# A change to a kernel

A Trainium2 kernel in raw Bass. Each change is traced through the code before it is run; then its result is given, and at the end why.

## The inputs

From the reference program:

~~~python
D_MODEL = 1024
BATCH = 1
SEQ = 256
DEPTH = 2
PLE_DIM = 256
DIFF_HEADS = 8
DIFF_HEAD_DIM = 64
DIFF_V_DIM = 2 * DIFF_HEAD_DIM
MLA_HEADS = 8
MLA_Q_RANK = 384
MLA_KV_RANK = 256
MLA_NOPE_DIM = 64
MLA_ROPE_DIM = 32
MLA_V_DIM = 64
ROPE_THETA = 10000.0
REL_BUCKETS = 32
REL_MAX_DIST = 128
DENSE_FF = 2816
N_EXPERTS = 8
TOP_K = 2
EXPERT_FF = 3584
EXPERT_BLOCK = 128
Q_BLOCK = 128
EPS = 1e-5
DEEPNORM_ALPHA = (2.0 * DEPTH) ** 0.25
DEEPNORM_BETA = (8.0 * DEPTH) ** -0.25
N_DENSE = (DEPTH + 1) // 2
N_MOE = DEPTH // 2
DIFF_Q_COLS = DIFF_HEADS * 2 * DIFF_HEAD_DIM
DIFF_K_COLS = DIFF_HEADS * 2 * DIFF_HEAD_DIM
DIFF_V_COLS = DIFF_HEADS * DIFF_V_DIM
GATE_COLS = 2 * D_MODEL
IN_SIZES = (DIFF_Q_COLS, DIFF_K_COLS, DIFF_V_COLS, MLA_Q_RANK, MLA_KV_RANK, MLA_ROPE_DIM, GATE_COLS)
IN_SPLIT_IDX = [sum(IN_SIZES[:j + 1]) for j in range(len(IN_SIZES) - 1)]
IN_COLS = sum(IN_SIZES)
GRID_W = 64
EPS_2 = 1e-6
A_HEADS = 8
A_KV_HEADS = 2
A_HEAD_DIM = 64
A_BLOCK = 128
def setup_inputs(seed=0):
    out = dict(first_inputs(seed))
    for name, value in second_inputs(seed + 1).items():
        if name != "x":
            out[name + "_2"] = value
    return out
def setup_inputs(seed=0):
    import zlib
    import numpy as np
    out = dict(_drawn_inputs(seed))
    spreads = {}
    factors = {'b_gate': 4.847,
     'diff_subln_g': 3.43,
     'mla_q_norm_g': 4.995,
     'mla_kv_norm_g': 7.088,
     'q_norm_g_2': 8.0,
     'k_norm_g_2': 8.0}
    for name, (base, spread) in spreads.items():
        noise = np.random.default_rng([zlib.crc32(name.encode()), seed]).standard_normal(out[name].shape)
        drawn = base * np.exp(spread * noise) if base else spread * noise
        out[name] = jnp.asarray(drawn.astype(out[name].dtype))
    for name, factor in factors.items():
        out[name] = (out[name] * factor).astype(out[name].dtype)
    return out
~~~

## The kernel

This version passes the check below. Parts that the changes do not touch are left out, as marked.

~~~python
import math
from contextlib import ExitStack
from dataclasses import dataclass
import concourse.bass as bass
from concourse import mybir
from concourse.alu_op_type import AluOpType as ALU
F32 = mybir.dt.float32
F32R = mybir.dt.float32r
I32 = mybir.dt.int32
I16 = mybir.dt.int16
ACT = mybir.ActivationFunctionType
AX = mybir.AxisListType
# ... lines 13 to 16 left out
AHEAD = 2
# ... lines 18 to 22 left out
JOINT = {("wo", 0, 1): "m0", ("wo", 1, 1): "m1", ("wo2", 0, 1): "f20", ("wo2", 1, 1): "f21", ("dn", 0, 1): "n1",
# ... lines 24 to 27 left out
THIRD = 344
# ... lines 29 to 42 left out
class Counts:
    def __init__(self, new):
        self.new, self.sems, self.n, self.known, self.found = new, {}, {}, None, {}
    def up(self, name, *keys, by=1):
        if name not in self.sems:
            self.sems[name] = self.new(name)
        self.n[name] = self.n.get(name, 0) + by
# ... lines 50 to 58 left out
class Memory:
    def __init__(self, nc, ctx):
# ... lines 61 to 64 left out
        self.ps = [ctx.enter_context(nc.psum_tensor(f"ps{i}", [128, 1024], F32)) for i in range(4)]
# ... lines 66 to 69 left out
        self.xT = hl("xT", [128, 8, 256], ctx, "right")
        self.ident = t("ident", [128, 128])
# ... lines 72 to 81 left out
    def first(self, t, hl, c):
        self.bias, self.cmask = t("bias", [128, 8, 384], F32, c), t("cmask", [128, 384], F32, c)
        self.cos, self.sin = t("cos", [128, 2, 16], F32, c), t("sin", [128, 2, 16], F32, c)
        self.lamb, self.lq = t("lamb", [128, 2], F32, c), t("lq", [128, 4, 64], F32, c)
# ... lines 86 to 189 left out
    def grid(self, t, hl, c):
# ... lines 191 to 193 left out
        with ExitStack() as c1:
# ... lines 195 to 199 left out
            self.cv.append(self.cin[1][:, :, 2:258])
# ... lines 201 to 209 left out
        self.S = [t(f"S{k}", [128, 2, 4, 64], F32, c) for k in range(2)]
# ... lines 211 to 217 left out
class Gemm:
    def __init__(self, stage, x, W, form, kt, n0, w, needs=()):
        self.stage, self.x, self.form, self.kt, self.n0, self.w, self.needs = stage, x, form, kt, n0, w, needs
        self.split = self.fresh = self.early = None
        if form == "b":
            self.units = [(W, 0, kt, n0 + c, min(256, w - c)) for c in range(0, w, 256)]
        elif form == "m":
            self.units = [(W, k, 2, n0, w) for k in range(0, kt, 2)]
        else:
            self.units = [(W, k, min(4, kt - k), n0, w) for k in range(0, kt, 4)]
class Plan:
    def __init__(self, a, m, lead=True):
        self.a, self.m, self.slot, self.gemms, self.order = a, m, {}, {}, []
        for i in range(2):
            self.mixer(i)
            self.ffn(i)
        for l in range(2):
            self.mixer2(l)
            self.ffn2(l)
        self.units, self.unit, self.end, self.whole, self.before = [], {}, [], [], []
        held, hold = set(JOINT.values()), 0
        for step in self.order:
            late = step[0] in ("ln", "rms", "out") and step[1] in held
            if step[0] == "u":
                self.unit[step[1:]] = len(self.units)
                self.whole.append(self.gemms[step[1]].form == "m")
                self.units.append(self.gemms[step[1]].units[step[2]])
                late = step[1] in JOINT and step[2] == len(self.gemms[step[1]].units) - 1
            if step[0] == "u" and step[1][0] == "zb" and step[1][2] == 1:
                hold = 1 + step[2]
            elif step[0] in ("kq", "qkT"):
                hold = 1 if step[0] == "kq" else 0
            self.end.append(len(self.units) + (step[0] == "soon") - late - hold - AHEAD * (step[0] == "embed"))
        for u in range(len(self.units)):
            v = u - NHL
            while v >= 0 and self.whole[v]:
                v -= NHL
            self.before.append(v)
        self.last = self.order.index(("u", ("e2", 7), 13))
        self.next_block = self.unit[("e2", 7), 13] + 1
        self.split = {g.split for g in self.gemms.values()} | {"m0", "m1"}
    def gemm(self, key, *args):
        self.gemms[key] = Gemm(*args)
        return [("u", key, j) for j in range(len(self.gemms[key].units))]
    def mixer(self, i):
        a, m = self.a, self.m
        W = a["w_in"][i]
        xt = [("xT", f"{'xf'[i]}0", 1)]
        job = []
        for nm, n0 in (("q", 0), ("k", 1024)):
            for cb in range(2):
                job += self.gemm((nm, i, cb), "qkv", m.xT, W, "b", 8, n0 + 512 * cb, 512, xt)
        for cb in range(2):
            job += self.gemm(("v", i, cb), "qkv", m.xT, W, "a", 8, 2048 + 512 * cb, 512, xt)
        o = self.order
        far, bias = lambda *n: [("far", k) for k in n], lambda *n: [("bias", k) for k in n]
        cq = self.gemm(("cq", i), "mla", m.xT, W, "a", 8, 3072, 384, xt)
        ck = self.gemm(("ck", i), "mla", m.xT, W, "a", 8, 3456, 288, xt)
# ... lines 276 to 279 left out
        if i == 1:
            self.gemms["cq", i].split = "f0"
        else:
            self.gemms["q", 0, 0].fresh = "x0"
# ... lines 284 to 308 left out
        for cb in (2, 3, 0, 1):
            job += self.gemm(("g", i, cb), "gate", m.xT, W, "a", 8, 3744 + 512 * cb, 512, xt)
# ... lines 311 to 331 left out
        self.gemms["bd", i, 0].early = True
# ... lines 333 to 338 left out
    def ffn(self, i):
        a, m, o = self.a, self.m, self.order
        xt = [("xT", f"m{i}", 1)]
        pg, pp = [], []
        for cb in range(2):
            if i == 0:
                pg.append(self.gemm(("pg", i, cb), "ple", m.xT, a["w_ple_gate"][i], "a", 8, 512 * cb, 512, xt))
# ... lines 346 to 348 left out
        if i == 0:
            o += pg[0] + pg[1]
            for cb in range(6):
                for nm, W in (("w1", a["dense_w1"][0]), ("w3", a["dense_w3"][0])):
                    o += self.gemm((nm, cb), "ffn", m.xT, W, "b", 8, 512 * cb, min(512, 2816 - 512 * cb), xt)
# ... lines 354 to 356 left out
        else:
            W = a["w_route_gate"]
            pr = [self.gemm(("pr", c), "route", m.xT, W, "a", 8, THIRD * c, THIRD, xt) for c in range(3)]
# ... lines 360 to 384 left out
    def mixer2(self, l):
        a, m, o = self.a, self.m, self.order
        W = a["w_in_2"][l]
        o += [("rms", f"n{l}")]
        xt = [("xT", f"n{l}", 1)]
        din = []
        for j in range(3):
            din.append(self.gemm(("dc", l, j), "conv", m.xT, W, "b", 8, 768 + 512 * j, 512, xt))
        zb = [self.gemm(("zb", l, k), "conv", m.xT, W, "a", 8, 2304 + 272 * k, 272, xt) for k in range(2)]
        job = []
        for col in range(4):
            job += self.gemm(("gm", l, col), "gate", m.xT, W, "a", 8, 2848 + 512 * col, 512, xt)
        o += [("cstart", l)]
        o += self.gemm(("qa", l), "grid", m.xT, W, "a", 8, 0, 512, xt)
        self.gemms["qa", l].split = f"n{l}"
        o += self.gemm(("ka", l), "grid", m.xT, W, "a", 8, 512, 256, xt)
# ... lines 401 to 403 left out
        oat = [self.gemm(("oat", l, cb), "gate", m.oaT2, a["w_o_attn_2"][l], "a", 4, 512 * cb, 512, [("obT2", l)])
# ... lines 405 to 411 left out
        o += [u[13], ("qks", l, 1)] + tap(2, 3) + [gp[3]] + tap(2, 4) + [("beta", l, 2), ("sig", l, 2), ("silu", l, 2), ("qkn", l)]
        o += [zb[1][0], ("obT2", l), zb[1][1], ("ctr", l, 2), ("dd", l)]
        self.delta(l, oat[0] + oat[1] + job[6:])
        for cb in range(2):
            o += self.gemm(("od", l, cb), "merge2", m.obT3, a["w_o_dn_2"][l], "a", 4, 512 * cb, 512, [("odT", l)])
        o += [("mdT", l, 0), ("mdT", l, 1)]
        for cb in range(2):
            o += self.gemm(("wo2", l, cb), "merge2", m.mT2, a["w_out_2"][l], "a", 8, 512 * cb, 512,
                           [("mdT", l, 0), ("mdT", l, 1)])
    def delta(self, l, fill):
        o = self.order
        o += [("kq", l, 0), ("kq", l, 1)]
        for t in range(2):
            o += [("de", l, t, 0), ("de", l, t, 1), ("gram", l, t)]
        o += [("qkT", l, 0, 0), ("qkT", l, 0, 1)] + fill[0:1] + [("qkT", l, 1, 0), ("qkT", l, 1, 1)]
        o += [("M0", l, 0, d) for d in range(2)]
        for step in range(2):
            K = [(l, step, d) for d in range(2)]
            o += [("t0",) + k for k in K]
            for k in range(1, 6):
                scan = step == 1 and k < 3
                o += [("lq", k) + c for c in K]
                if scan:
                    o += [("s1", l, 0, k - 1)]
                if k in (3, 4):
                    o += [("kd",) + K[k - 3]]
                if k == 5:
                    o += [("dr",) + c for c in K]
                o += [("lu", k) + c for c in K]
                if scan:
                    o += [("s2", l, 0, k - 1)]
# ... lines 443 to 446 left out
            if step == 0:
                o += [("M0", l, 1, d) for d in range(2)]
# ... lines 449 to 451 left out
    def ffn2(self, l):
        a, m, o = self.a, self.m, self.order
        o += [("rms", f"f2{l}"), ("fstart", l)]
        xt = [("xT", f"f2{l}", 1)]
        for cb in range(6):
            for k in range(2):
                o += self.gemm(("up", l, cb, k), "ffn2", m.xT, a["w_up_2"][l], "b", 8, 2816 * k + 512 * cb,
                               min(512, 2816 - 512 * cb), xt)
        self.gemms["up", l, 0, 0].fresh = f"f2{l}"
# ... lines 461 to 465 left out
class Engine:
# ... lines 467 to 476 left out
        _, step, d = K
# ... lines 478 to 482 left out
    def run(self):
        order, j = self.p.order, 0
        while j < len(order):
            if order[j][0] == "begin":
                n = j
                while order[n][0] != "finish":
                    n += 1
                self.experts(j + 1, n)
                j = n
            else:
                self.step(j)
            j += 1
    def step(self, j):
        self.j = j
        n = min(self.p.end[j] + AHEAD, len(self.p.units))
        if j <= self.last_held:
            n = min(n, self.p.next_block)
        self.ahead(n)
        self.do(self.p.order[j])
    def more(self):
        self.ahead(min(self.p.end[self.j] + 1 + AHEAD, len(self.p.units)))
    def ahead(self, n):
        while self.next_unit < n:
            self.weights(self.next_unit)
            self.next_unit += 1
    def weights(self, u):
        pass
    def experts(self, j0, j1):
        state = self.state()
        n = dict(self.c.n)
        with self.e.If(self.most > SLOTS):
            self.tiles = 2
            for j in range(j0, j1):
                self.step(j)
        self.restore(state)
# ... lines 518 to 526 left out
class Tensor(Engine):
    def __init__(self, k, e):
        super().__init__(k, e)
        self.n, self.open, self.free, self.opened = 0, set(), [(), (), (), ()], None
        self.used = [0, 0, 0, 0]
    def state(self):
        return super().state(), self.n, set(self.open), list(self.free), list(self.used)
    def restore(self, state):
        super().restore(state[0])
        self.n, self.open, self.free, self.used = state[1], set(state[2]), list(state[3]), list(state[4])
# ... lines 537 to 568 left out
    def do(self, step):
        what, a = step[0], step[1:]
        if what == "u":
            self.unit(*a)
        elif what == "embed":
            self.e.wait_ge(*self.at("ld", "ident"))
# ... lines 575 to 655 left out
        elif what in ("dd", "de", "kq", "gram", "qkT", "t0", "lq", "lu", "du", "s1", "s2"):
            self.delta(what, *a)
        elif what == "odT":
            self.e.wait_ge(*self.at("odn", a[0]))
            ps, src = self.fill(("odT",) + a, ("odT",) + a), self.m.odn[:, :, :, :].rearrange("p y h n -> p y (h n)")
            for y in range(2):
                for k in range(4):
                    ins = self.e.transpose(ps[:, y * 512 + k * 128:y * 512 + k * 128 + 128], src[:, y, k * 128:k * 128 + 128],
                                           self.m.ident[:, :])
# ... lines 665 to 672 left out
    def joint(self, g):
        G, n = self.p.gemms[g], len(self.p.gemms[g].units)
        if n == 2:
            self.fill(g, ("ev",) + g)
        ps, (xh, xl) = self.psum(*g), G.x
        for t in range(2):
            c = slice(t * 128, t * 128 + 128)
            for j in (n - 2, n - 1):
                u = self.p.unit[g, j]
                _, k0, kc, n0, w = self.p.units[u]
# ... lines 683 to 694 left out
    def unit(self, g, j):
        if g in JOINT and j >= len(self.p.gemms[g].units) - 2:
            if j == len(self.p.gemms[g].units) - 1:
                self.joint(g)
            return
        G, u = self.p.gemms[g], self.p.unit[g, j]
# ... lines 701 to 703 left out
        _, k0, kc, n0, w = self.p.units[u]
        (xh, xl), kt, last = G.x, G.kt, j == len(G.units) - 1
# ... lines 706 to 708 left out
        ps = self.psum(*g)
# ... lines 710 to 712 left out
        elif len(G.needs) == len(G.units):
# ... lines 714 to 722 left out
        if G.form == "b":
            for c in range(w // 128):
                o = (n0 - G.n0) // 128 + c
                s = slice(c * 128, c * 128 + 128)
                if j == 0 and c == 0 and G.fresh:
                    out = ps[:, o * 256:o * 256 + 256]
                    for h in range(2):
                        self.e.wait_ge(*self.at("hiT", "xT", G.fresh, 1, h))
# ... lines 731 to 733 left out
                    self.e.wait_ge(*self.at("xT", G.fresh, 1))
# ... lines 735 to 740 left out
        else:
# ... lines 742 to 754 left out
            for t in tiles:
                c = slice(t * 128, t * 128 + 128)
                if j == 0 and G.split:
                    if t == 1:
                        self.normed(G.split, 1)
                    self.e.wait_ge(*self.at("hiT", "xT", G.split, t, 0))
# ... lines 761 to 763 left out
                    self.e.wait_ge(*self.at("xT", G.split, t, 0))
# ... lines 765 to 767 left out
                if j == 1 and G.split:
                    self.e.wait_ge(*self.at("xT", G.split, t))
# ... lines 770 to 779 left out
    def turned(self, stage, src, key, k0, kc):
        ps = self.fill(key, key)
        for k in range(kc):
            for t in range(2):
                o = (k * 2 + t) * 128
                ins = self.e.transpose(ps[:, o:o + 128], src[:, t, (k0 + k) * 128:(k0 + k + 1) * 128],
                                       self.m.ident[:, :])
        ins.then_inc(*self.up("turned_" + stage, ("full",) + key))
    def normed(self, tag, t):
        if tag[0] == "n" or tag[0:2] == "f2":
            self.tile("ln", self.m.hrm, tag, t, ("rms", tag, t, 0), ("rms", tag, t, 1))
        elif tag != "f1":
            self.tile("ln", self.m.x, tag, t, *([("ld", "x", t)] * 2 if tag == "x0" else [("ln", tag, t, c) for c in range(2)]))
    def tile(self, stage, src, tag, t, *ready):
        ps = self.fill(("xT", tag, t), ("xT", tag, t))
        self.awake(ps, {("n0", 0): 8, ("f20", 1): 3, ("f21", 1): 3}.get((tag, t), 0))
        for c in range(2):
            self.e.wait_ge(*self.at(*ready[c]))
            for k in range(4 * c, 4 * c + 4):
                ins = self.e.transpose(ps[:, k * 128:k * 128 + 128], src[:, t, k * 128:k * 128 + 128], self.m.ident[:, :])
            ins.then_inc(*self.up("turned_" + stage, ("full", "xT", tag, t, c)))
    def awake(self, ps, n):
        wide = self.m.ident[:, :].unsqueeze(1).broadcast_to([128, 4, 128])
        for k in range(n):
            self.e.matmul(ps[:, 0:512], self.m.ident[:, :], wide, start=True, stop=True)
    def heads(self, stage, src, key, h0, hc, dk):
        ps = self.fill(key, key)
        for h in range(hc):
            for t in range(2):
                ins = self.e.transpose(ps[0:dk, (h * 2 + t) * 128:(h * 2 + t + 1) * 128], src[:, t, h0 + h, 0:dk],
                                       self.m.ident[:, :])
        ins.then_inc(*self.up("turned_" + stage, ("full",) + key))
    def distances(self, i):
        e, m, key = self.e, self.m, ("far", i)
        ps = self.fill(key, ("bias", i))
        self.open.add(self.p.slot[key])
        if i == 0:
            e.wait_ge(*self.at("nT"))
            e.wait_ge(*self.at("pick"))
        for j in range(4 if i < 8 else 8):
# ... lines 820 to 827 left out
        e, m, ps = self.e, self.m, self.psum("far", i)
# ... lines 829 to 847 left out
        ps = self.fill(("ms", i, hp), ("ms", i, hp))
# ... lines 849 to 855 left out
    def turn_scores(self, stage, s, key, ready, b, nb):
        self.e.wait_ge(*self.at(*ready))
        ps = self.fill(key, key)
        for q in range(2):
            for k in range(nb):
                ins = self.e.transpose(ps[:, q * 512 + k * 128:q * 512 + k * 128 + 128],
                                       s[:, b, q, k * 128:k * 128 + 128], self.m.ident[:, :])
# ... lines 863 to 865 left out
        ps = self.fill(("mp", i, hp), ("ob", i, hp))
# ... lines 867 to 879 left out
        ps = self.fill(("ds", i, h), ("ds", i, h))
# ... lines 881 to 886 left out
    def diff_turn(self, i, h):
        e, m, b = self.e, self.m, h % 2
        ps = self.fill(("dv", i, h), ("oa", i, h))
        self.open.add(self.p.slot["dv", i, h])
        e.wait_ge(*self.at("dw", i, h))
        for k in range(3):
            ins = e.transpose(ps[:, k * 128:k * 128 + 128], m.w[:, b, k * 128:k * 128 + 128], m.ident[:, :])
# ... lines 894 to 896 left out
        ps = self.psum("dv", i, h)
# ... lines 898 to 911 left out
    def rounds(self, g, j):
        G, w, ps = self.p.gemms[g], self.weight(g, j), self.psum(*g)
# ... lines 914 to 922 left out
    def whole(self, g, j):
        e, m, G, u = self.e, self.m, self.p.gemms[g], self.p.unit[g, j]
        ex, pair, last = g[1], g[0] == "e13", j == len(G.units) - 1
# ... lines 926 to 963 left out
    def both(self, ps, g, j, t):
        G, w = self.p.gemms[g], self.weight(g, j)
# ... lines 966 to 973 left out
        ps = self.fill(("pos",), ("cnt",))
# ... lines 975 to 984 left out
        ps = self.fill(key, key)
# ... lines 986 to 992 left out
    def lift(self, ex):
        e, m = self.e, self.m
        ps = self.fill(("xe", ex), ("xe", ex, 0), ("xe", ex, 1))
        e.wait_ge(*self.at("xg", ex, 0))
        n = SLOTS if self.tiles == 1 else 128
        for c in range(2):
            for k in range(4 * c, 4 * c + 4):
                ins = e.transpose(ps[:, k * 128:k * 128 + n], m.xg[0:n, 0, k * 128:k * 128 + 128], m.ident[0:n, 0:n])
            ins.then_inc(*self.up("turned_moe", ("full", "xe", ex, c)))
    def upper(self, ex):
        e, m = self.e, self.m
        ps = self.fill(("xu", ex))
# ... lines 1005 to 1007 left out
        for k in range(8):
            ins = e.transpose(ps[:, k * 128:k * 128 + 128], m.xg[:, 1, k * 128:k * 128 + 128], m.ident[:, :])
        ins.then_inc(*self.c.up("mm_low", ("full", "xu", ex)))
        e.wait_ge(*self.at("xu", ex))
    def turn(self, ex):
        e, m = self.e, self.m
        ps = self.fill(("turn", ex), ("selgT", ex))
        e.wait_ge(*self.at("sel", ex))
        for s in range(2):
            for q in range(2):
                o = s * 256 + q * 128
                ins = e.transpose(ps[:, o:o + 128], m.selg[:, q, 96 + s * 128:224 + s * 128], m.ident[:, :])
        ins.then_inc(*self.up("turned_moe", ("full", "turn", ex)))
        ps = self.fill(("turn3", ex), ("selgT", ex))
        for i in range(3):
            for q in range(2):
                o = i * 256 + q * 128
                ins = e.transpose(ps[:, o:o + 128], m.selg[:, q, 32 * i:32 * i + 128], m.ident[:, :])
        ins.then_inc(*self.up("turned_moe", ("full", "turn3", ex)))
    def across(self, ex, cb):
        e, m = self.e, self.m
        ps = self.fill(("ac", ex, cb), ("hTd" if self.tiles == 1 else "hTe", ex, cb))
# ... lines 1030 to 1032 left out
        for k in range(4):
            for t in range(2):
                o = k * 256 + t * 128
                ins = e.transpose(ps[:, o:o + 128], m.hb[:, cb % 2, t, k * 128:k * 128 + 128], m.ident[:, :])
        ins.then_inc(*self.c.up("mm_low", ("full", "ac", ex, cb)))
    def scatter(self, q):
        e, m = self.e, self.m
        ps = self.fill(("sc", q), ("y", q))
        tok = slice(q * 128, q * 128 + 128)
        e.wait_ge(*self.at("combined", q))
        for c in range(2):
            e.matmul(ps[:, 512 * c:512 * c + 512], m.ident[:, :], m.y1[:, q, 512 * c:512 * c + 512], start=True, stop=False,
# ... lines 1045 to 1062 left out
    def conv_turn(self, l, j):
        e, m = self.e, self.m
        key = ("ctr", l, j)
        ps = self.fill(key, key)
        e.wait_ge(*self.at("cv", l, j))
        for q in range(2):
            for k in range(4):
                ins = e.transpose(ps[:, q * 512 + k * 128:q * 512 + k * 128 + 128], m.cv[j][:, k, q * 128:q * 128 + 128],
                                  m.ident[:, :])
        ins.then_inc(*self.up("turned_conv", ("full",) + key))
    def grid_turn(self, l):
        e, m = self.e, self.m
        ps = self.fill(("gTq", l), ("gTq", l))
        for r in range(4):
            for t in range(2):
                o = (r * 2 + t) * 128
                ins = e.transpose(ps[:, o:o + 128], m.qk[:, t, 2 * r:2 * r + 2, :].rearrange("p h n -> p (h n)"),
                                  m.ident[:, :])
        ins.then_inc(*self.up("turned_grid", ("full", "gTq", l)))
        ps = self.fill(("gTk", l), ("gTk", l))
        for g in range(2):
            for t in range(2):
                o = (g * 2 + t) * 128
                ins = e.transpose(ps[:, o:o + 128], m.kk2[:, t, g, :, :].rearrange("p a n -> p (a n)"), m.ident[:, :])
# ... lines 1087 to 1091 left out
        ps = self.fill(("gs", l, hp), ("gexp", l, hp))
# ... lines 1093 to 1100 left out
        ps = self.fill(("gp", l, hp), ("ob2", l, hp))
# ... lines 1102 to 1110 left out
    def delta(self, what, *a):
        if what in ("dd", "de", "kq", "gram", "qkT"):
# ... lines 1113 to 1117 left out
    def delta_front(self, what, l, t=0, d=0):
        e, m = self.e, self.m
        key = (what, l, t, d) if what in ("de", "qkT") else (what, l, t) if what != "dd" else (what, l)
        if what == "dd":
# ... lines 1122 to 1132 left out
            for c in range(2):
                ins = e.matmul(v(ALL, 512 * c + 64), m.mk[64 * c:64 * c + 64, 2, 0:1].broadcast_to([64, 128]), g(c),
# ... lines 1135 to 1141 left out
        elif what == "kq":
# ... lines 1143 to 1145 left out
            for j in range(2):
                for r_ in range(4):
                    ins = e.transpose(ps[:, j * 512 + r_ * 128:j * 512 + r_ * 128 + 128],
                                      m.qkv[:, 1 - j, t, r_ * 128:r_ * 128 + 128], m.ident[:, :])
        elif what == "gram":
            e.wait_ge(*self.at("kq", l, t))
            ps = self.fill(key, ("Q0", l, t, 1))
            kq = m.W[t][:, :, :].rearrange("p j (r n) -> p j r n", r=4)
            for j in range(2):
                for r_ in range(4):
                    for c in range(2):
                        for a_ in range(2):
                            hp, s = slice(64 * a_, 64 * a_ + 64), slice(64 * c, 64 * c + 64)
                            w = a_ * 512 + j * 256 + r_ * 64
                            ins = e.matmul(ps[s, w:w + 64], kq[hp, j, r_, s], kq[hp, 0, r_, s], start=True, stop=True)
# ... lines 1161 to 1171 left out
    def turn_pairs(self, out, src):
        for r_ in range(4):
            ins = self.e.transpose(out(r_), src[:, 128 * r_:128 * r_ + 128], self.m.ident[:, :])
        return ins
    def delta_inverse(self, what, *a):
# ... lines 1177 to 1187 left out
        elif what == "lq":
# ... lines 1189 to 1209 left out
        ps = self.fill(("u", l, step), ("u", l, step, 1))
# ... lines 1211 to 1229 left out
        first, S = step == 0 and n == 0, m.S[n % 2]
# ... lines 1231 to 1262 left out
        ps = self.fill(("s2",) + N, ("S",) + N)
# ... lines 1264 to 1289 left out
def bands(ps, n=2):
# ... lines 1291 to 1301 left out
class Scalar(Engine):
    def weights(self, u):
        _, _, kc, _, w = self.p.units[u]
# ... lines 1305 to 1322 left out
    def do(self, step):
        e, m, what, a = self.e, self.m, step[0], step[1:]
        if what == "u":
            g, G = a[0], self.p.gemms[a[0]]
            if a[1] == len(G.units) - 1:
                self.product(g, G)
# ... lines 1329 to 1331 left out
        elif what == "tables":
            e.activation(m.pick[:, :, :], m.ident[:, :].unsqueeze(2).broadcast_to([128, 128, 32]), ACT.Copy) \
# ... lines 1334 to 1450 left out
        elif what in ("dd", "de", "kq", "qkT", "t0", "lq", "du", "s2"):
# ... lines 1452 to 1486 left out
    def product(self, g, G):
        e, m, nm = self.e, self.m, g[0]
        if nm in ("bo", "bd", "wo", "w2", "w3", "oat", "od", "wo2", "dn"):
# ... lines 1490 to 1496 left out
        ps = self.psum(*g)
# ... lines 1498 to 1509 left out
        elif nm in ("cq", "ck"):
            dst = m.cq if nm == "cq" else m.ck
            e.activation(dst[:, :, :], bands(ps)[:, :, 0:G.w], ACT.Copy).then_inc(*self.up("a_latent", ("ev",) + g))
        elif nm == "uq":
            e.activation(m.qr[:, :, G.n0:G.n0 + G.w], bands(ps)[:, :, 0:G.w], ACT.Copy) \
# ... lines 1515 to 1647 left out
    def layernorm(self, tag):
# ... lines 1649 to 1654 left out
        if tag in JOINT.values():
# ... lines 1656 to 1658 left out
    def tile_high(self, tag, t, stage="ln"):
        ps = bands(self.psum("xT", tag, t), 8)
        for c in range(2):
            k = slice(4 * c, 4 * c + 4)
            self.high(stage, ("xT", tag, t, c), ps[:, k, :], self.m.xT[0][:, k, t * 128:t * 128 + 128])
    def rms(self, tag):
        l = int(tag[-1])
        g = ("dn", l - 1) if tag[0] == "n" else ("wo2", l)
        if tag == "n0":
# ... lines 1668 to 1683 left out
    def squares(self, t):
        for c in range(2):
            self.e.wait_ge(*self.at("ln", "f1", t, c))
            self.square("n0", t, c)
# ... lines 1688 to 1691 left out
    def delta(self, what, *a):
# ... lines 1693 to 1708 left out
        elif what == "kq":
            self.copy(("kq",) + a, ("kq",) + a, m.W[a[1]][:, :, :], 0, 1024, 2)
# ... lines 1711 to 1714 left out
        elif what == "lq":
            e.wait_ge(*self.at("full", "lq", *a))
            e.activation(bands(m.Q[d][:, :]), bands(self.psum("lq", *a))[:, :, 0:256], ACT.Copy).then_inc(*self.up("a_delta", ("q",) + a))
# ... lines 1718 to 1728 left out
            for d in range(2):
                K = a + (d,)
                e.wait_ge(*self.at("full", "dT", *K))
                ps = bands(self.psum("dT", *K))
                e.activation(m.dwT[d][:, :, :].rearrange("p r (c n) -> p c r n", c=2),
                             ps[:, :, 0:256].rearrange("p c (r n) -> p c r n", r=4), ACT.Copy).then_inc(*self.up("a_delta", ("wT",) + K))
                e.activation(bands(m.qdT[d].rearrange("p r n -> p (r n)")), ps[:, :, 256:512], ACT.Copy) \
                    .then_inc(*self.up("a_delta", ("qdT",) + K))
    def copy(self, full, key, dst, o, n, parts=0):
        src = self.psum(*full)[:, o:o + n]
        self.e.wait_ge(*self.at("full", *full))
        self.e.activation(dst, src.rearrange("p (r n) -> p r n", r=parts) if parts else src, ACT.Copy) \
            .then_inc(*self.up("a_delta", key))
class Vector(Engine):
    def weights(self, u):
        _, _, kc, _, w = self.p.units[u]
        n = kc * w
        if self.p.whole[u] or u - self.p.next_block in (0, 1):
            return
        self.e.wait_ge(*self.at("hi", u))
        self.e.tensor_tensor(self.m.lo[u % NHL][:, 0:n], self.m.raw[u % NRAW][:, 0:n],
                             self.m.hi[u % NHL][:, 0:n].bitcast(F32), ALU.subtract) \
            .then_inc(*self.c.up("w_lo", ("lo", u)))
    def low(self, stage, key, src, dst, sl, *keys):
        self.e.wait_ge(*self.at("hiT", *key))
        self.e.tensor_tensor(dst[1][sl], src, dst[0][sl].bitcast(F32), ALU.subtract) \
            .then_inc(*self.up("lo_" + stage, key, *keys))
    def rsqrt(self, key, dst, src, scale, eps, post=1.0):
        e = self.e
        e.wait_ge(*self.prev)
        e.tensor_scalar(dst, src, scale, eps, ALU.mult, ALU.add).then_inc(*self.up("d_root", ("rs",) + key))
        e.wait_ge(*self.at("sqrt", *key))
        e.reciprocal(dst, dst).then_inc(*self.up("d_root"))
        if post != 1.0:
            e.wait_ge(*self.prev)
            e.tensor_scalar(dst, dst, post, None, ALU.mult).then_inc(*self.up("d_root"))
    def do(self, step):
        e, m, what, a = self.e, self.m, step[0], step[1:]
        if what == "u":
            g, G = a[0], self.p.gemms[a[0]]
            if a[1] == len(G.units) - 1:
                self.product(g, G)
        elif what == "embed":
            for t in range(2):
                self.tile_low("x0", t)
        elif what == "tables":
            self.tables()
        elif what == "angles":
            self.angles()
        elif what == "far":
            i = a[0]
            e.wait_ge(*self.at("full", "far", i))
            e.tensor_scalar(m.ge[i % 2], self.psum("far", i)[:, :], m.own[:, 4:5], None, ALU.is_ge) \
                .then_inc(*self.up("d_bias", ("reach", i)))
        elif what == "bias":
            self.put_bias(a[0])
# ... lines 1785 to 1792 left out
        elif what == "ms":
            b = a[1] % 2
            mb = m.cmask[:, :].unsqueeze(1).broadcast_to([128, 2, 384])
# ... lines 1796 to 1906 left out
        elif what == "qkn":
# ... lines 1908 to 1910 left out
            for j in range(2):
                x3 = m.qkv[:, j].rearrange("p t (h n) -> p (t h) n", n=64)
                ins = e.tensor_tensor(x3, x3, m.rs[:, 16 * j:16 * j + 16].unsqueeze(2).broadcast_to([128, 16, 64]), ALU.mult)
            ins.then_inc(*self.up("d_grid", ("qkn", a[0])))
        elif what in ("dd", "de", "gram", "M0", "lu", "dr", "du"):
            self.delta(what, *a)
        elif what in ("s1", "s2"):
# ... lines 1918 to 1938 left out
    def tables(self):
# ... lines 1940 to 1962 left out
        e.tensor_tensor(m.dtf[:, :, :], self.psum("step")[:, 0:8].unsqueeze(1).broadcast_to([128, 4, 8]),
                        m.own[:, 0:4].unsqueeze(2).broadcast_to([128, 4, 8]), ALU.mult).then_inc(*self.up("d_table"))
# ... lines 1965 to 1969 left out
    def put_bias(self, i):
        e, m, ps = self.e, self.m, self.psum("far", i)
        e.wait_ge(*self.at("full", "bias", i))
        if i < 8:
# ... lines 1974 to 1976 left out
            mask = m.cmask[:, :].rearrange("p (a n) -> p a n", a=3)[:, 0:3:2, k].unsqueeze(1).broadcast_to([128, 8, 2, 16])
        else:
# ... lines 1979 to 1981 left out
            mask = m.cmask[:, k].unsqueeze(1).broadcast_to([128, 8, 32])
# ... lines 1983 to 2034 left out
    def rope(self, i):
# ... lines 2036 to 2040 left out
        for t in range(2):
            for src, nh in ((q4[:, t, :, 64:96], 8), (m.ck[:, t, 256:288].unsqueeze(1), 1)):
                cs = m.cos[:, t, :].unsqueeze(1).broadcast_to([128, nh, 16])
                sn = m.sin[:, t, :].unsqueeze(1).broadcast_to([128, nh, 16])
# ... lines 2045 to 2054 left out
            e.tensor_copy(m.kk[:, t, :, 64:96], m.ck[:, t, 256:288].unsqueeze(1).broadcast_to([128, 8, 32])) \
# ... lines 2056 to 2061 left out
    def heads_out(self, stage, full, sm, ob, key):
# ... lines 2063 to 2066 left out
        for q in range(2):
            po = bands(self.psum(*full))[:, :, (1 - q) * 64:(1 - q) * 64 + 64]
            oo = ob[:, 1 - q, 128 * hp:128 * hp + 128].rearrange("p (m n) -> p m n", m=2)
            rb = sm[:, b, q::2].unsqueeze(2).broadcast_to([128, 2, 64])
            ins = e.tensor_tensor(oo, po, rb, ALU.mult)
        ins.then_inc(*self.up("d_" + stage, key))
    def products_of_lambda(self, i):
        e, m = self.e, self.m
        for k in range(4):
            e.wait_ge(*self.at("ld", "lq", i, k))
        e.tensor_tensor(m.lq[:, 0, :], m.lq[:, 0, :], m.lq[:, 1, :], ALU.mult)
        e.tensor_tensor(m.lq[:, 2, :], m.lq[:, 2, :], m.lq[:, 3, :], ALU.mult).then_inc(*self.up("d_diff"))
        e.wait_ge(*self.prev)
        e.reduce_sum(m.lamb[:, :], m.lq[:, 0:4:2, :], AX.X).then_inc(*self.up("d_diff", ("lam", i)))
# ... lines 2081 to 2087 left out
    def diff_scores(self, i, h):
# ... lines 2089 to 2091 left out
        bb = m.bias[:, h, :].unsqueeze(1).broadcast_to([128, 2, 384])
# ... lines 2093 to 2111 left out
    def diff_norm(self, i):
# ... lines 2113 to 2122 left out
        e.tensor_tensor(o16, o16, r.unsqueeze(2).broadcast_to([128, 16, 128]), ALU.mult).then_inc(*self.up("d_diff"))
        e.wait_ge(*self.prev)
        e.wait_ge(*self.at("ld", "sg", i))
        e.tensor_tensor(o16, o16, m.sg[:, :].unsqueeze(1).broadcast_to([128, 16, 128]), ALU.mult) \
            .then_inc(*self.up("d_diff", ("dnorm", i)))
    def layernorm(self, tag):
# ... lines 2129 to 2135 left out
        for t in range(2):
# ... lines 2137 to 2157 left out
            if tag == "f1" and t:
                self.rms_tile("n0", 0)
# ... lines 2160 to 2174 left out
        xx, ps = (m.y0 if g[0] == "w2" else m.x)[:, t, 512:1024], bands(self.psum(*g))[:, t, :]
# ... lines 2176 to 2181 left out
    def tile_low(self, tag, t, stage="ln"):
        ps = bands(self.psum("xT", tag, t), 8)
        for c in range(2):
            k = slice(4 * c, 4 * c + 4)
            self.low(stage, ("xT", tag, t, c), ps[:, k, :], self.m.xT, (ALL, k, slice(t * 128, t * 128 + 128)),
                     *([("xT", tag, t)] if c else []))
    def product(self, g, G):
        e, m, nm = self.e, self.m, g[0]
        if g in JOINT:
# ... lines 2191 to 2193 left out
        ps = self.psum(*g)
# ... lines 2195 to 2220 left out
        elif nm in ("bd", "od"):
# ... lines 2222 to 2238 left out
        elif nm in ("wo2", "dn"):
# ... lines 2240 to 2279 left out
        elif nm == "oat":
# ... lines 2281 to 2284 left out
    def gated(self, c):
        e, m = self.e, self.m
        o, n0 = (8, 0) if c == 0 else (0, THIRD * c - 8)
        gE, cols = m.gE1[:, :, o:THIRD], slice(n0, n0 + THIRD - o)
# ... lines 2289 to 2299 left out
    def rank(self):
# ... lines 2301 to 2303 left out
        rb = m.rv[:, :].unsqueeze(1).broadcast_to([128, 2, 8])
        wide = lambda x_: x_.unsqueeze(2).broadcast_to([128, 2, 8])
        for s in range(2):
            e.tensor_reduce(m.mm[:, s, :], m.lgt[:, :, :], AX.X, ALU.max).then_inc(*self.up("d_route"))
            e.wait_ge(*self.prev)
            e.tensor_tensor(m.ky[:, :, :], m.lgt[:, :, :], wide(m.mm[:, s, :]), ALU.is_equal).then_inc(*self.up("d_route"))
# ... lines 2310 to 2314 left out
            e.tensor_tensor(m.oh[:, s, :, :], rb, wide(m.kx[:, :]), ALU.is_equal).then_inc(*self.up("d_route"))
# ... lines 2316 to 2327 left out
    def places(self):
        e, m = self.e, self.m
        rb = m.rv[:, :].unsqueeze(1).broadcast_to([128, 2, 8])
# ... lines 2331 to 2361 left out
    def route(self):
        e, m = self.e, self.m
        wide = lambda x_: x_.unsqueeze(2).broadcast_to([128, 2, 8])
        e.wait_ge(*self.at("g12s"))
        e.tensor_tensor(m.gz[:, :, :], m.g12[:, 1:3, :], m.off7[:, :, :], ALU.mult)
        for s in range(2):
            ins = e.tensor_tensor(m.oh[:, s, :, :], m.oh[:, s, :, :], wide(m.g12[:, 1 + s, :]), ALU.mult)
# ... lines 2369 to 2374 left out
        ps = self.psum("pos")
# ... lines 2376 to 2398 left out
    def rms(self, tag):
# ... lines 2400 to 2402 left out
        for t in range(2):
            if tag != "n0":
# ... lines 2405 to 2407 left out
            if tag != "n0" or t:
                self.rms_tile(tag, t)
        self.tile_low(tag, 1)
        if tag != "n0":
# ... lines 2412 to 2426 left out
    def head_norm(self, sem, key, x3, n, g, sq, o, scale, post, done, first=()):
# ... lines 2428 to 2434 left out
        e.tensor_tensor(x3, x3, r.unsqueeze(2).broadcast_to([128, n, 64]), ALU.mult).then_inc(*self.up(sem, done))
        if g is not None:
            e.wait_ge(*self.prev)
            e.tensor_tensor(x3, x3, g.unsqueeze(1).broadcast_to([128, n, 64]), ALU.mult).then_inc(*self.up(sem, done))
# ... lines 2439 to 2466 left out
    def grid_rope(self, l, t):
# ... lines 2468 to 2471 left out
        tb = lambda k: m.gr[:, t, k, :].rearrange("p (a n) -> p a n", a=2).unsqueeze(1).broadcast_to([128, 10, 2, 16])
# ... lines 2473 to 2484 left out
        e.tensor_copy(m.kk2[:, t], m.qk[:, t, 8:10, :].unsqueeze(2).broadcast_to([128, 2, 2, 64])) \
            .then_inc(*self.up("d_grid", ("grope", l, t)))
    def beta(self, l, k):
        e, m = self.e, self.m
        dl = m.bd[:, :, 16:32]
        dtb = m.al[:, 1, :].unsqueeze(1).broadcast_to([128, 2, 16])
        alb = m.al[:, 0, :].unsqueeze(1).broadcast_to([128, 2, 16])
# ... lines 2492 to 2507 left out
    def delta(self, what, *a):
        e, m, K = self.e, self.m, a[-3:]
        l, d = a[0], a[-1]
        wide = lambda x_, n=64: x_.unsqueeze(2).broadcast_to([128, 8, n])
        heads = lambda x_: x_.rearrange("p (h n) -> p h n", h=8)
        mask = lambda k: m.mk[:, k, :].unsqueeze(1).broadcast_to([128, 8, 64])
# ... lines 2514 to 2528 left out
        elif what == "de":
# ... lines 2530 to 2533 left out
            e.tensor_tensor(heads(m.E[d]), heads(self.psum("de", *a)[:, 0:512]), wide(sm(0, t, d)), ALU.subtract) \
# ... lines 2535 to 2537 left out
        elif what == "gram":
            t, ps = a[1], bands(self.psum("gram", *a))
            product = lambda j: ps[:, :, 256 * j:256 * j + 256].rearrange("p a (r n) -> p a r n", r=4)
            e.wait_ge(*self.at("full", "gram", *a))
            for d in range(2):
                e.wait_ge(*self.at("e2", *a, d))
                e.tensor_tensor(halves(m.A[t][d]), product(0), halves(m.E[d]), ALU.mult).then_inc(*self.up("d_delta", ("A0",) + a + (d,)))
                if t == 1:
                    e.wait_ge(*self.at("full", "qkT", l, 0, d))
                e.tensor_tensor(halves(m.Q[d][:, :]), product(1), halves(m.E[d]), ALU.mult) \
                    .then_inc(*self.up("d_delta", ("Q0",) + a + (d,)))
        elif what == "M0":
            U = heads(self.first_inverse(K))
            e.wait_ge(*self.at("M0", *K))
# ... lines 2552 to 2557 left out
        elif what == "dr":
            t = K[1] ^ d
            kh, vh = (heads(m.qkv[:, j, t, :]) for j in (1, 2))
            e.wait_ge(*self.at("full", "lq", 5, *K))
            e.tensor_tensor(m.R[d][:, :, 0:64], vh, wide(m.bd[:, t, 8 * d:8 * d + 8]), ALU.mult)
            e.tensor_tensor(m.R[d][:, :, 64:128], kh, wide(sm(3, t, d)), ALU.mult).then_inc(*self.up("d_delta", ("R",) + K))
        else:
            for d in range(2):
                t, K = a[1] ^ d, a + (d,)
                e.wait_ge(*self.at("full", "lu", 5, *K))
                e.tensor_tensor(heads(m.Q[d][:, :]), heads(m.qkv[:, 0, t, :]), wide(sm(1, t, d)), ALU.mult) \
                    .then_inc(*self.up("d_delta", ("qf",) + K))
    def delta_scan(self, what, l, step, n):
# ... lines 2571 to 2573 left out
        before = (l, step, 0) if n else (l, 0, 1)
        if what == "s1":
# ... lines 2576 to 2586 left out
            for d in range(2):
                g = m.gt[:, n ^ d, step ^ d, 4 * d:4 * d + 4].unsqueeze(2).broadcast_to([128, 4, 64])
# ... lines 2589 to 2591 left out
        ps = self.psum("s2", *N)
# ... lines 2593 to 2641 left out
class Pool(Engine):
# ... lines 2643 to 2654 left out
    def load(self, key, dst, src):
# ... lines 2656 to 2660 left out
        self.landed.append((self.c.sems[name], self.c.n[name]))
    def rows(self, key, dst, src, n):
        self.load(key, dst, src.broadcast_to([128, n]))
# ... lines 2664 to 2673 left out
    def do(self, step):
        e, m, w, what, a = self.e, self.m, self.a, step[0], step[1:]
# ... lines 2676 to 2678 left out
        elif what == "lnorm":
# ... lines 2680 to 2682 left out
            for k, nm in enumerate(("lambda_q1", "lambda_k1", "lambda_q2", "lambda_k2")):
                self.rows(("lq", i, k), m.lq[:, k, :], w[nm][i:i + 1, :], 64)
# ... lines 2685 to 2748 left out
        elif what == "rms" and a[0] == "n0":
            e.wait_ge(*self.at("full", "e2", 7))
            self.rows(("gn", "n0"), m.gn[:, :], w["norm_mix_g_2"][0:1, :], 1024)
            for u in (self.p.next_block, self.p.next_block + 1):
                _, _, kc, _, wd = self.p.units[u]
# ... lines 2754 to 2764 left out
        elif what == "cstart":
            l = a[0]
            e.wait_ge(*self.at("xT", f"n{l}", 1))
# ... lines 2768 to 2775 left out
        elif what == "dd":
# ... lines 2777 to 2781 left out
            for t in range(2):
                for d in range(2):
                    e.tensor_tensor(self.spread(t, d).rearrange("p (h n) -> p h n", h=8),
                                    m.bd[:, t, 16 + 8 * d:24 + 8 * d].unsqueeze(2).broadcast_to([128, 8, 64]),
                                    m.mk[:, 1 - d, :].unsqueeze(1).broadcast_to([128, 8, 64]), ALU.mult) \
# ... lines 2787 to 2791 left out
        elif what == "zn":
# ... lines 2793 to 2796 left out
            e.tensor_tensor(zs, zs, m.ng[:, :].unsqueeze(1).broadcast_to([128, 16, 64]), ALU.mult) \
# ... lines 2798 to 2801 left out
        elif what == "M0":
            self.delta_mask(0, *a)
        elif what == "lq":
            self.delta_mask(*a)
        elif what == "kd":
# ... lines 2807 to 2810 left out
            e.tensor_tensor(heads(m.kd[d][:, :]), heads(m.qkv[:, 1, t, :]),
                            m.dsm[:, 2, t, 8 * d:8 * d + 8].unsqueeze(2).broadcast_to([128, 8, 64]), ALU.mult) \
                .then_inc(*self.up("p_delta", ("kd",) + a))
        elif what == "fstart":
            l = a[0]
            e.wait_ge(*self.at("xT", f"f2{l}", 1))
# ... lines 2817 to 2824 left out
    def delta_decayed(self, l, t, d):
# ... lines 2826 to 2828 left out
        e.tensor_tensor(heads(m.A[t][d][:, :]), heads(m.A[t][d][:, :]),
                        m.bd[:, t, 8 * d:8 * d + 8].unsqueeze(2).broadcast_to([128, 8, 64]), ALU.mult) \
            .then_inc(*self.up("p_delta", ("Ab", l, t, d)))
    def delta_mask(self, k, l, step, d):
# ... lines 2833 to 2835 left out
        if k > 1:
            e.wait_ge(*self.at("full", "lq", k - 1, *K))
# ... lines 2838 to 2844 left out
        e.tensor_tensor(heads(m.E[d] if k else self.first_inverse(K)), heads(m.A[t][d][:, :]),
                        m.mk[:, 4 + 6 * d + k, :].unsqueeze(1).broadcast_to([128, 8, 64]), ALU.mult) \
            .then_inc(*self.up("p_delta", (("E", k) if k else ("M0",)) + K))
class Sync(Engine):
# ... lines 2849 to 2851 left out
    def run(self):
        e, m, p = self.e, self.m, self.p
        e.dma_start(m.ident[:, :], self.a["c_ident"]).then_inc(*self.c.up("ident", ("ld", "ident"), by=16))
# ... lines 2855 to 2857 left out
        for u, (_, _, kc, _, w) in enumerate(p.units):
            if u >= NRAW:
                e.wait_ge(*self.at("unit" if p.whole[u - NRAW] else "lo", u - NRAW))
            src = self.a["units"][o:o + 128 * kc * w].rearrange("(p n) -> p n", p=128)
# ... lines 2862 to 2875 left out
def program(nc, a, out):
    with ExitStack() as ctx:
        m = Memory(nc, ctx)
        plan = Plan(a, m)
        size = sum(128 * kc * w for _, _, kc, _, w in plan.units)
        a["units"] = nc.dram_tensor("in_units_dram", (size,), F32, kind="ExternalInput").ap()
# ... lines 2882 to 2903 left out
    return plan.units
def laid_out(units):
    import numpy as np
    rows = [W[k0 * 128:(k0 + kc) * 128, n0:n0 + w].reshape(kc, 128, w).transpose(1, 0, 2).reshape(-1)
            for W, k0, kc, n0, w in units]
# ... lines 2909 to 2916 left out
def constants():
# ... lines 2918 to 2930 left out
    for low in (True, False):
        for k in range(6):
# ... lines 2933 to 2935 left out
            ms.append(blk & (up % (2 * b) >= b) & (dn % (2 * b) < b))
# ... lines 2937 to 2940 left out
    step = np.tile(np.eye(32) - np.eye(32, k=1), (1, 4)).astype(f)
# ... lines 2942 to 2977 left out
~~~

## The check

Each version is built for the chip and then run in the instruction-level simulator with its race detector on. The run must end, and the outputs must be finite and agree with the reference within bounds. A version can fail by a data race, a semaphore race, a deadlock, NaN or inf, wrong values, a read of memory that it has not written, or a refusal by the build. The simulator fills memory that was never written with NaN and refuses most reads of bytes that still belong to an earlier tile.

## Change 1, to the kernel above

~~~diff
--- before.py
+++ after.py
@@ -792,16 +792,28 @@
             self.tile("ln", self.m.x, tag, t, *([("ld", "x", t)] * 2 if tag == "x0" else [("ln", tag, t, c) for c in range(2)]))
     def tile(self, stage, src, tag, t, *ready):
         ps = self.fill(("xT", tag, t), ("xT", tag, t))
-        self.awake(ps, {("n0", 0): 8, ("f20", 1): 3, ("f21", 1): 3}.get((tag, t), 0))
+        self.awake(ps, {("n0", 0): 5, ("f20", 1): 2, ("f21", 1): 2}.get((tag, t), 0))
         for c in range(2):
             self.e.wait_ge(*self.at(*ready[c]))
             for k in range(4 * c, 4 * c + 4):
                 ins = self.e.transpose(ps[:, k * 128:k * 128 + 128], src[:, t, k * 128:k * 128 + 128], self.m.ident[:, :])
             ins.then_inc(*self.up("turned_" + stage, ("full", "xT", tag, t, c)))
     def awake(self, ps, n):
-        wide = self.m.ident[:, :].unsqueeze(1).broadcast_to([128, 4, 128])
-        for k in range(n):
-            self.e.matmul(ps[:, 0:512], self.m.ident[:, :], wide, start=True, stop=True)
+        x = self.m.xT[0]
+        flat = x[:, :, :].rearrange("p k n -> p (k n)")
+        one = flat[:, 0:512]
+        forms = [(ps[:, 0:512], one), (ps[:, 0:512], flat[:, 0:1024].rearrange("p (n a) -> p a n", a=2)[:, 0, :]),
+                 (ps[:, :].rearrange("p (a n) -> p n a", a=2)[:, 0:256, :], one),
+                 (ps[:, 0:512], x[:, 0, 0:128].unsqueeze(1).broadcast_to([128, 4, 128])),
+                 (ps[:, 0:512], flat[:, 0:512].rearrange("p (a b) -> p b a", b=16)),
+                 (ps[:, 0:256], flat[:, 0:256])]
+        for k in range(n if n < 4 else 0):
+            for j in range(2):
+                for out, moving in forms[j:j + 1]:
+                    self.e.matmul(out, x[:, 0, 0:128], moving, start=True, stop=True)
+        for out, moving in (forms[0:1]+forms[4:5]) if n > 4 else ():
+            for j in range(n):
+                self.e.matmul(out, x[:, j % 2, 0:128], moving, start=True, stop=True)
     def heads(self, stage, src, key, h0, hc, dk):
         ps = self.fill(key, key)
         for h in range(hc):
~~~

### Trace

1. Inventory.
   - In `tile`, the `awake` counts change: `("n0", 0)` from 8 to 5, and `("f20", 1)` and `("f21", 1)` from 3 to 2. This touches the number of filler matmuls into the slot that `fill(("xT", tag, t), ...)` returns.
   - In `awake`, the operands change. The stationary operand was `m.ident` and is now `x[:, 0, 0:128]` or `x[:, j % 2, 0:128]`, with `x = self.m.xT[0]`. The moving operand was a broadcast of `m.ident` and is now a view of `xT[0]`. The output is still PSUM columns 0:512 of the slot. No semaphore wait or increment is added.

2. Trips through the new `awake`.
   - For `n = 0` both loops are empty; the `forms` list is still built.
   - For `n = 5` the first loop has `range(0)`. The second takes `forms[0]` and `forms[4]`, five matmuls each, ten in total.
   - For `n = 2` the first loop has k = 0, 1 and j = 0, 1. It issues `forms[0]` and `forms[1]` twice each, four in total. The second loop is empty because `n > 4` is false.

3. Shapes. `xT` is made by `hl("xT", [128, 8, 256], ...)`, so `flat` is [128, 2048].
   - `one` covers flat 0:512, which is k = 0 and 1 with all 256 columns.
   - `forms[1]` takes flat 0, 2, ..., 1022, which is the even columns of k = 0..3.
   - `forms[4]` is a [128, 16, 32] view over flat 0:512.
   - Each used output is `ps[:, 0:512]`, 512 fp32 or 2 KiB, one bank. This is the limit that the Trainium skill's PSUM page gives for one matmul. The moving count is 512 each time. The old form also had a three-dimensional moving operand against a flat output.
   - The stationary operand is 128 by 128, with step 1. The partition dimension is dim 0 everywhere. The unused forms slice within bounds: `ps` viewed as [128, 512, 2] and cut to 256.

4. Does the junk in PSUM reach a result? The transposes that follow write columns k*128 for k = 0..7, so 0:1024, overwriting all 512 filler columns. They sit on the same queue, and the skill states that matmuls start and complete in program order. The filler values never survive, so whatever `xT[0]` holds cannot give wrong numbers through this path.

5. Who writes `xT[0]`? `Scalar.tile_high` does: `self.high(stage, ("xT", tag, t, c), ps[:, k, :], self.m.xT[0][:, k, t * 128:t * 128 + 128])`. Its input is the PSUM of tile t half c, published by the Tensor increment `("full", "xT", tag, t, c)` at the end of each half in `tile`. Vector reads `xT[0]` in `low`, which cannot conflict with a read by TensorE.

6. Case `("n0", 0)`. Is `xT[0]` written by then, and at rest? The earlier tags `x0`, `m0`, `f0` and `m1` filled all eight k and both column halves. The `pr` GEMMs read `m.xT` with need `("xT", "m1", 1)`, published by Vector's `low` after its wait on `hiT`. So those writes are ordered before Tensor's later work. The next writer is Scalar's `tile_high("n0", 0)`. Its source is produced by the transposes issued after these ten matmuls on the same in-order queue, so the reads complete before the increments that release the write. This site closes as initialised and ordered.

7. Case `("f20", 1)`. Which tile 0 accesses precede it? `("xT", "f20", 0)` runs `tile` with n = 0 and issues eight transposes. Half 0 increments `("full", "xT", "f20", 0, 0)` after k = 0..3; half 1 follows. On that first increment Scalar may write `xT[0][:, 0:4, 0:128]`.

8. Tensor then enters `tile(..., "f20", 1)`: first `fill`, next `awake`, and only afterwards `wait_ge(*self.at(*ready[c]))`. The new `awake` reads `x[:, 0, 0:128]` as weights, and flat 0:512 or the even columns of k = 0..3 as the moving operand. Those bytes include columns 0:128 of k = 0..3, exactly what Scalar is writing for tile 0 half 0.

9. Is Tensor ordered behind that write by another wait? Three candidates:
   - A split GEMM waits on `hiT ... t, 0` for t = 0 before calling `normed(G.split, 1)`. That would cover tile 0 half 0. However, `f20` is set with `self.gemms["up", l, 0, 0].fresh = f"f2{l}"`, not `split`, and `up` has form "b". The printed fresh path waits on `hiT` for tile 1, halves 0 and 1, and comes after both tiles.
   - `fill` waits for the slot's previous occupant. Tile 1's predecessor is an earlier occupant of one of the four two-bank tensors. With tile 0's own slot still in evacuation, nothing in that release names `hiT` of tile 0.
   - The `ready` waits name `("rms", tag, t, 1)`-type keys and come after the fillers.
   The Tensor branch for `rms` and the body of `fill` are among omitted lines; the printed lines give no wait on `("hiT", "xT", "f20", 0, 0)` between.

10. Could the access be ordered the other way, with Scalar waiting for the fillers? Scalar needs only tile 0's `full` increments, which precede the fillers in the queue. So neither side waits for the other: a read by TensorE and a write by ScalarE on the same SBUF bytes. The skill says that engines run in parallel and synchronise only through semaphores. The old code read `m.ident`, settled since its load, so this conflict is new. `("f21", 1)` repeats it.

11. Weighing. The PSUM result, the shapes and the `n0` site hold. The unsynchronised read of `xT[0]` while Scalar fills tile 0 of `f20` follows on any schedule, since no semaphore links the two. It changes no value, so the race detector is the expected first objector. A wait in the omitted lines is the remaining way to a pass. The forecast is a data race at `("f20", 1)`.

Verdict before the run: it fails with a data race (chance of passing: 17 in 100).

### Result

The version failed with a data race.

~~~text
RaceCondition: Single-core race (core 0)
WRITE(xTh_13) without proper synchronization with prior op READ(xTh_13) which is PE instruction #14986, but this WRITE is only synchronized with PE instructions through #14978.
Prior Instruction I-28657 :  PE Matmult out=[dt.float32@ps1_set:[[1024, 128], [1, 512]]] in=[dt.float32r@xTh_13_set:[[2048, 128], [2, 512]], dt.float32r@xTh_13_set:[[2048, 128], [1, 128]]] start_tensor_calc=True stop_tensor_calc=True tile_size=(128, 128) tile_position=(0, 0) 
Current Instruction I-3671 : ACT Activation wait:S[turned_ln]>=21 out=[dt.float32r@xTh_13_set:[[2048, 128], [256, 4], [1, 128]]] in=[dt.float32@ps2_set:[[1024, 128], [1, 512]], 0, 1, 0] func=ActivationFunctionType.Copy  update:S[hi_ln]++1
~~~

## Trying a fix

Step 8 found this fault. READ is PE #14986, `forms[1]` (step 2, 512 elements) writing tile 1's slot `ps1`. WRITE is ScalarE's copy from `ps2`, which waits only for `turned_ln` 21, likely `f20` tile 0 half 0, PE #14978. The fillers need bytes that no such copy writes.

~~~diff
--- before.py
+++ after.py
@@ -809,7 +809,6 @@
                  (ps[:, 0:256], flat[:, 0:256])]
         for k in range(n if n < 4 else 0):
-            for j in range(2):
-                for out, moving in forms[j:j + 1]:
-                    self.e.matmul(out, x[:, 0, 0:128], moving, start=True, stop=True)
+            for moving in (x[:, 0:4, 128:256], x[:, :, 128:256:2]):
+                self.e.matmul(ps[:, 0:512], x[:, 0, 128:256], moving, start=True, stop=True)
         for out, moving in (forms[0:1]+forms[4:5]) if n > 4 else ():
             for j in range(n):
~~~

At `f20` and `f21`, both operands now come from columns 128:256, while ScalarE's tile 0 copies write columns 0:128. Columns 128:256 were filled for `n0` or `n1` and already waited for by the products; their next copy waits for transposes queued behind the fillers. Each moving view still holds 512 elements, in steps 1 and 2, and the count stays four. The risk is a left-out alias of `xT` or a later fault at another site. Chance of passing: 88 in 100.

The patched version passed the check.

The run confirms that the fillers, moved to columns 128:256, no longer meet the tile 0 copies; the patched version was not run on a chip. The patch cures the race at `f20`, and by the same call at `f21`, without a wait, so the fillers may still run at the same time as the tile 0 copies. It gives up the single contiguous run of `forms[0]` at these sites and leaves `forms[1]` unused. "need bytes that no such copy writes" is too strong: a wait on `hiT` of tile 0 before the fillers would also order the pair.

## Why change 1 failed

The message's rule is that a write must be synchronised with a prior read of the same bytes; the skill pages say that engines order themselves only through semaphores. Before the change the fillers read `m.ident`, loaded once, so no copy into `xT[0]` could meet them.

On a chip the code shows no harm: the filler result in `ps[:, 0:512]` is overwritten by the transposes on the same in-order queue, and the read does not alter Scalar's write. Only the checker objects.

The trace in hindsight. Steps 8 to 10 decided it: the fillers sit before the `ready` waits, and Scalar needs only tile 0's half increments.

Step 8 is false in "include columns 0:128 of k = 0..3": `forms[0]` covers every column of k = 0 and 1, but `forms[1]` covers only even columns of k = 2 and 3. The overlap stands.

Step 9 rested on the left-out `fill` body and `rms` branch. The result settles that doubt: nothing hidden ordered the pair. The message does not report the repeat at `("f21", 1)`. The patched version reads only columns 128:256 at both sites, and its pass also bears out step 6 on `("n0", 0)`, whose fillers it leaves as the change wrote them.

To carry over. When filler matmuls are switched from a constant tile to a live buffer, check that every write of the same bytes by another engine is ordered before or after the new reads; an increment issued earlier on the same queue may already have released such a write. A discarded result does not exempt the read from the race detector.
